# A change to a kernel

A Trainium2 kernel in raw Bass. Each change is traced through the code before it is run; then its result is given, and at the end why.

## The inputs

From the reference program:

~~~python
D_MODEL = 1024
BATCH = 1
SEQ = 512
DEPTH = 1
HEAD_DIM = 64
ATTN_HEADS = 8
ATTN_KV_HEADS = 2
ATTN_GROUP = ATTN_HEADS // ATTN_KV_HEADS
RET_HEADS = 8
ATTN_WIDTH = ATTN_HEADS * HEAD_DIM
KV_WIDTH = ATTN_KV_HEADS * HEAD_DIM
RET_WIDTH = RET_HEADS * HEAD_DIM
MIX_WIDTH = ATTN_WIDTH + RET_WIDTH
IN_PROJ = ATTN_WIDTH + 2 * KV_WIDTH + 4 * RET_WIDTH
WINDOW = 128
BLOCK = 128
RET_CHUNK = 128
ROPE_THETA = 10000.0
D_FF = -(-8 * D_MODEL // (3 * 256)) * 256
EPS = 1e-6
NEG_INF = -1e30
D_FF_2 = 2816
MLSTM_HEADS = 4
MLSTM_DQK = 128
MLSTM_DV = 256
MLSTM_CHUNK = 64
CONV_WIDTH = 4
FOX_HEADS = 16
FOX_DH = 64
FOX_BLOCK = 128
N_MOD = 9
MLSTM_QK = MLSTM_HEADS * MLSTM_DQK
MLSTM_V = MLSTM_HEADS * MLSTM_DV
FOX_W = FOX_HEADS * FOX_DH
MIX_SPLITS = (MLSTM_QK, MLSTM_QK, MLSTM_V, MLSTM_V, MLSTM_HEADS, MLSTM_HEADS, FOX_W, FOX_W, FOX_W, FOX_HEADS, D_MODEL, D_MODEL)
MIX_WIDTH_2 = 2 * MLSTM_QK + 2 * MLSTM_V + 2 * MLSTM_HEADS + 3 * FOX_W + FOX_HEADS + 2 * D_MODEL
def setup_inputs(seed=0):
    out = dict(first_inputs(seed))
    for name, value in second_inputs(seed + 1).items():
        if name != "x":
            out[name + "_2"] = value
    return out
def setup_inputs(seed=0):
    import zlib
    import numpy as np
    out = dict(_drawn_inputs(seed))
    spreads = {}
    factors = {'attn_norm_w': 2.814,
     'q_norm_w': 8.0,
     'k_norm_w': 8.0,
     'attn_sink': 8.0,
     'ret_norm_w': 6.735,
     'ffn_norm_w': 4.19,
     'b_ada_2': 4.579,
     'ffn1_norm_g_2': 8.0,
     'mix_norm_g_2': 8.0,
     'conv_b_2': 64.0,
     'mlstm_norm_g_2': 64.0,
     'fox_q_norm_g_2': 8.0,
     'fox_k_norm_g_2': 8.0,
     'ffn2_norm_g_2': 8.0,
     'conv_w_2': 8.0}
    for name, (base, spread) in spreads.items():
        noise = np.random.default_rng([zlib.crc32(name.encode()), seed]).standard_normal(out[name].shape)
        drawn = base * np.exp(spread * noise) if base else spread * noise
        out[name] = __import__('jax').numpy.asarray(drawn.astype(out[name].dtype))
    for name, factor in factors.items():
        out[name] = (out[name] * factor).astype(out[name].dtype)
    return out
~~~

## The kernel

This version passes the check below. Parts that the changes do not touch are left out, as marked.

~~~python
from contextlib import ExitStack
import numpy as np
import concourse.bass as bass
from concourse import mybir
F32 = mybir.dt.float32
F32R = mybir.dt.float32r
BF16 = mybir.dt.bfloat16
ALU = mybir.AluOpType
ACT = mybir.ActivationFunctionType
AX = mybir.AxisListType
P = 128
S = 512
D = 1024
KC = D // P
NB = S // P
DH = 64
# ... lines 17 to 23 left out
AH = 8
RH = 8
MH = 4
DQK = 128
DV = 256
# ... lines 29 to 35 stand in the diff
TILE = {}
_n = _q = 0
for _name, _count in (("att", N_ATT), ("ret", N_RET), ("out", N_OUT), ("ff0", N_FF), ("down0", N_DOWN),
                      ("ff1", N_FF), ("down1", N_DOWN), ("mlstm", N_MLSTM), ("fox", N_FOX),
# ... lines 40 to 45 left out
for _name, _count in (("attn_norm", KC), ("ffn_norm", KC), ("ffn1_norm", KC), ("mix_norm", KC), ("ffn2_norm", KC),
                      ("q_norm", 1), ("k_norm", 1), ("ret_norm", RH // 2), ("sink", AH), ("decay_f", RH),
                      ("decay_b", RH), ("b_ada", NMOD * KC), ("b_gates", 1), ("b_mlstm", 6 * MH),
# ... lines 49 to 53 left out
PRIMED = ("act_lo", "ada_acc", "evac0", "evac1", "f_qk", "m_conv", "m_nMd", "m_out", "m_qk", "m_turned", "m_values",
          "m_weighted", "m_gated", "m_normed", "m_y", "mg", "mg_lo", "norm_sum", "probs_scaled", "rope_out", "row_split", "ssum",
          "w_lo", "x_lo0", "x_lo1", "y_lo", "yb_lo")
def build(nc, x_in, cols_in, const_in, rel_in, w_in, wd_in, ada_in, c_in, gates_in, out):
    ctx = ExitStack()
    with ctx:
        def sb(name, shape, dt=F32, scope=ctx):
            return scope.enter_context(nc.sbuf_tensor(name, shape, dt))
        sems = {}
        def sem(name):
            if name not in sems:
                sems[name] = ctx.enter_context(nc.semaphore(name))
            return sems[name]
        def primed(count):
            return count + 1
# ... lines 69 to 78 left out
        ident = sb("ident", [P, P])
        ones = sb("ones", [P, P])
# ... lines 81 to 91 left out
        lg = sb("lg", [P, 2 * RH])
# ... lines 93 to 97 left out
        aprod = sb("aprod", [P, 2, S], F32, ffs)
        adaw = sb("adaw", [P, 2, D], F32, ffs)
        crow = sb("crow", [P, D], F32, ffs)
        ffs.close()
# ... lines 102 to 109 stand in the diff
        leconst = sb("leconst", [P, P], F32, abs_)
        rraw = sb("rraw", [P, 2, S], F32, abs_)
        rsq = sb("rsq", [P, S], F32, abs_)
        rr = sb("rr", [P, S], F32, abs_)
        rt = sb("rt", [P, 2, S], F32, abs_)
        qall = sb("qall", [P, AH // 2, S], F32, abs_)
        wqs = sb("wqs", [P, 2, S], F32R, abs_)
        wks = sb("wks", [P, 2, S], F32R, abs_)
# ... lines 118 to 126 stand in the diff
        prob = sb("prob", [P, 2, S], F32, abs_)
        pT = sb("pT", [P, 2, S], F32, abs_)
        rsil = sb("rsil", [P, S], F32, abs_)
        ry = sb("ry", [P, S], F32, abs_)
        kf = ry
        abs_.close()
# ... lines 133 to 188 left out
        bank = [ctx.enter_context(nc.psum_tensor(f"bank{i}", [P, S], F32)) for i in range(8)]
# ... lines 190 to 197 left out
        BESIDE = ((0, 0, 4), (0, 4, 8), (1, 0, 3), (1, 3, 6), (1, 6, 8), (2, 0, 2), (2, 2, 4), (2, 4, 8))
        RET_BESIDE = ((0, 0, 4), (0, 4, 8), (1, 0, 4), (1, 4, 8), (2, 0, 2), (2, 2, 4), (2, 4, 6), (2, 6, 8))
        QT = 1 + AH // 2
        def keys(b):
            return max(0, b - 1), min(NB - 1, b + 1)
        def halves(e):
            return slice(e * DH, e * DH + DH), slice(DH - e * DH, P - e * DH)
        def window(k):
            lo, hi = keys(k % NB)
# ... lines 207 to 209 left out
        def _(sp):
# ... lines 211 to 221 left out
            def load_wide(i, per, n0, k):
                n = n0 - downs_before(n0) + k
                src = w_in[n] if i is None else w_in[bass.ds(i * per + n, 1)].rearrange("a p n -> (a p) n")
# ... lines 225 to 264 left out
        def _(pool):
# ... lines 266 to 271 left out
            def norm_lows(r):
                for c in range(1, KC, 2):
                    pool.wait_ge(sem("x_hi"), KC * r + c + 1)
                    nc.gpsimd.tensor_tensor(xl[:, c, :], tmp[c % 3], xh[:, c, :].bitcast(F32),
                                            ALU.subtract).then_inc(sem("x_lo1"), 1)
# ... lines 277 to 293 left out
        def _(pe):
            def slab(n, s, b, uses, ih, il, chunks, first=True, last=True, ready=None, part=None):
                lo, hi = part or (0, len(chunks))
# ... lines 297 to 300 left out
                for j in range(lo, hi):
# ... lines 302 to 306 left out
                    W = slice(j * P, j * P + P)
                    for a, (w, v) in enumerate(((whi, ih), (whi, il), (wlo, ih))):
                        mm = nc.tensor.matmul(proj[b][:], w[:, s, W], v[:, k, :], start=first and j == 0 and a == 0,
                                              stop=last and j == len(chunks) - 1 and a == 2, skip_group_check=True)
                if hi == len(chunks):
                    mm.then_inc(sem("mm_done"), 1)
            def wide(name, i, per, s, ready=None, ih=xh, il=xl, part=None):
                slab(i * per + (SLAB[name] + s), s % 2, s % 2, i * (per // 2) + (TILE[name] + s) // 2, ih, il,
                     range(KC), ready=ready, part=part)
            def norm_sum(r):
                pe.wait_ge(sem("ssum"), primed(KC * (r + 1)))
                nc.tensor.matmul(bank[4][:], ones[:], ssum[:], start=True, stop=True).then_inc(sem("norm_sum"), 1)
# ... lines 319 to 326 left out
            def transpose_values(src, dst_bank, done):
                for b in range(NB):
                    tr = nc.tensor.transpose(dst_bank[:, b * P:(b + 1) * P], src[:, b * P:(b + 1) * P], ident[:])
                tr.then_inc(sem(done), 1)
            pe.wait_ge(sem("ones"), 1)
            norm_sum(0)
            def sums_and_turn(p):
                pe.wait_ge(sem(f"evac{p % 2}"), primed(p // 2 + 1))
                pe.wait_ge(sem("rope_out"), primed(p))
                nc.tensor.matmul(bank[5][:], blk[:], rsq[:], start=True, stop=True).then_inc(sem("rope_ss"), 1)
                nc.tensor.matmul(bank[6][:], rot[:], rraw[:, p % 2, :], start=True, stop=True).then_inc(sem("rope_rot"), 1)
            def win_scores(t, k):
                e, b = k // NB, k % NB
                lo, hi = keys(b)
                H = slice(e * DH, e * DH + DH)
                if k == 0:
                    pe.wait_ge(sem("q_low"), t * 2 + 2)
# ... lines 344 to 350 stand in the diff
                nc.tensor.matmul(dst[:, 0:W], wqs[:, e, B], wks[:, e, C], start=True, stop=False, skip_group_check=True)
                mm = nc.tensor.matmul(dst[:, 0:W], wqs[H, e, B], wkl[H, C], start=False, stop=False, skip_group_check=True)
                if b > 0:
                    mm = nc.tensor.matmul(dst[:, 0:P], identb[:], geb[:], start=False, stop=b == NB - 1, skip_group_check=True)
                if b < NB - 1:
                    mm = nc.tensor.matmul(dst[:, W - P:W], identb[:], leb[:], start=False, stop=True, skip_group_check=True)
                mm.then_inc(sem("scores"), 1)
            def win_turn(t, k):
# ... lines 359 to 361 left out
                else:
                    pe.wait_ge(sem("rope_out"), primed(t * 2 + QT))
                for j in range(window(k) // P):
                    tr = nc.tensor.transpose(bank[5 + k % 2][:, j * P:(j + 1) * P], prob[:, k % 2, j * P:(j + 1) * P], ident[:])
                tr.then_inc(sem("pT_ready"), 1)
            def win_values(t, k):
                e, b = k // NB, k % NB
                lo, hi = keys(b)
                H = slice(e * DH, e * DH + DH)
                pe.wait_ge(sem("pT_copied"), t * 8 + (k + 1))
                if k == 0:
                    pe.wait_ge(sem("y_lo"), primed(t * 2))
                    pe.wait_ge(sem("vtok"), t + 1)
                for j in range(hi - lo + 1):
                    mm = nc.tensor.matmul(bank[7][H, b * P:(b + 1) * P], vtok[:, lo + j, H], pT[:, k % 2, j * P:(j + 1) * P],
                                          start=j == 0, stop=j == hi - lo, skip_group_check=True)
                mm.then_inc(sem("values"), 1)
            def ret_turn(t, j):
                pe.wait_ge(sem(f"evac{j}"), primed(t * 2 + (TILE["ret"] // 2 + 1)))
                if j == 0:
                    pe.wait_ge(sem("rope_out"), primed(t * 2 + QT))
# ... lines 383 to 405 stand in the diff
                    if k + 2 < 8:
                        win_scores(t, k + 2)
                    if k in (3, 6):
                        ret_turn(t, k // 6)
# ... lines 410 to 429 stand in the diff
                wide("att", 0, 2, p, ready=("x_lo", 0) if p == 0 else None, part=(0, KC // 2))
                if p == 1:
                    pe.wait_ge(sem("const_ready"), 1)
                if p > 0:
                    sums_and_turn(p - 1)
                if p == N_ATT - 1:
                    win_scores(0, 0)
                    win_scores(0, 1)
                wide("att", 0, 2, p, ready=("x_lo", 0) if p == 0 else None, part=(KC // 2, KC))
# ... lines 439 to 442 left out
            mixing_step(AH // 2 - 1, more=False)
            for s, lo, hi in ((0, 0, KC - 1), (1, 0, KC // 2), (0, KC - 1, KC), (1, KC // 2, KC)):
                wide("out", 0, 2, s, ready=("y_lo", 0), ih=yh, il=yl, part=(lo, hi))
            with pe.Fori(0, N_OUT // 2 - 1) as i:
                for s in range(2):
                    wide("out", i, 2, s + 2, ih=yh, il=yl)
# ... lines 449 to 464 left out
            for k in range(KC):
                pe.wait_ge(sem(f"x_lo{k % 2}"), primed(3 * (KC // 2) + k // 2 + 1))
                for a, (w, v) in enumerate(((ghi, xh), (ghi, xl), (glo, xh))):
                    mm = nc.tensor.matmul(bank[4][0:96, :], w[:, k * 96:(k + 1) * 96], v[:, k, :], start=k == 0 and a == 0,
                                          stop=k == KC - 1 and a == 2)
            mm.then_inc(sem("gates"), 1)
# ... lines 471 to 474 left out
            def mlstm_values(hd, b):
# ... lines 476 to 479 left out
                for j in range(3):
                    w = mv[:, b, j * P:(j + 1) * P] if j < 2 else ones[:]
                    mm = nc.tensor.matmul(bank[5 + j][:, b * P:S], w, sT[:, b % 2, 0:S - b * P], start=b == 0, stop=b == NB - 1,
                                          skip_group_check=True)
                mm.then_inc(sem("m_values"), 1)
            def mlstm_head(hd):
# ... lines 486 to 496 left out
                for b in range(NB):
                    tr = nc.tensor.transpose(bank[6][:, b * MH:(b + 1) * MH], arow[:, b * P:(b + 1) * P], ident[0:MH, 0:MH])
                tr.then_inc(sem("m_acol"), 1)
# ... lines 500 to 520 left out
            def fox_scores(t, tt, k):
                e, b = k // NB, k % NB
                H = slice(e * DH, e * DH + DH)
                W = (b + 1) * P
# ... lines 525 to 527 left out
                dst = bank[2 + k % 2]
# ... lines 529 to 531 left out
                nc.tensor.matmul(dst[:, W - P:W], identb[:], leb[:], start=False, stop=True,
                                 skip_group_check=True).then_inc(sem("scores"), 1)
            def fox_turn(t, k):
# ... lines 535 to 537 left out
                for j in range(b + 1):
                    tr = nc.tensor.transpose(bank[5 + k % 2][:, j * P:(j + 1) * P], fprob[:, k % 2, j * P:(j + 1) * P], ident[:])
                tr.then_inc(sem("pT_ready"), 1)
            def fox_values(t, k):
                e, b = k // NB, k % NB
                H = slice(e * DH, e * DH + DH)
# ... lines 544 to 547 left out
                for j in range(b + 1):
                    mm = nc.tensor.matmul(bank[7][H, b * P:(b + 1) * P], fv[:, j, H], fpT[:, k % 2, j * P:(j + 1) * P],
# ... lines 550 to 559 left out
            def fox_pair(i, tt, more=True):
                t = i * 2 + tt
                for k in range(8):
# ... lines 563 to 567 left out
                    j, lo, hi = BESIDE[k]
# ... lines 569 to 607 left out
        def _(act):
# ... lines 609 to 634 left out
            def inverse_root(name, i, src, dst, width):
                nc.scalar.activation(dst, src, ACT.Ln, scale=1.0 / width, bias=epsc[:]).then_inc(sem(name + "_ln"), 1)
                act.wait_ge(sem(name + "_ln"), i + 1)
                nc.scalar.activation(dst, dst, ACT.Exp, scale=-0.5).then_inc(sem(name + "_rstd"), 1)
            def norm(r, shift=None):
# ... lines 640 to 643 left out
                for c in range(KC):
                    act.wait_ge(sem("x_scaled"), KC * r + c + 1)
                    if shift is None:
                        nc.scalar.activation(xh[:, c, :], tmp[c % 3], ACT.Copy).then_inc(sem("x_hi"), 1)
                        continue
                    sh = modc[:, shift * KC + c:shift * KC + c + 1]
                    if c % 2:
                        nc.scalar.activation(tmp[c % 3], tmp[c % 3], ACT.Identity, bias=sh).then_inc(sem("x_shifted"), 1)
                        act.wait_ge(sem("x_shifted"), (r - 2) * (KC // 2) + c // 2 + 1)
                        nc.scalar.activation(xh[:, c, :], tmp[c % 3], ACT.Copy).then_inc(sem("x_hi"), 1)
# ... lines 654 to 656 left out
            act.wait_ge(sem("ones"), 1)
# ... lines 658 to 661 left out
            for dst, at, n in ((ident, 0, P), (blk, P, P), (rot, 2 * P, P), (ge, 3 * P, P), (leconst, 4 * P, P),
                               (cos, 5 * P, S), (sin, 5 * P + S, S)):
                act.dma_start(dst[:], const_in[:, at:at + n]).then_inc(sem("const_in"), 16)
            act.dma_start(rel[:], rel_in).then_inc(sem("rel_in"), 16)
# ... lines 666 to 668 left out
            def rope_tile(p):
                matmuls(p + 1)
                act.wait_ge(sem("rope_out"), primed(max(p - 1, 0)))
                nc.scalar.activation(rsq[:], proj[p % 2][:], ACT.Square)
                nc.scalar.activation(rraw[:, p % 2, :], proj[p % 2][:], ACT.Identity,
                                     scale=c1("q_norm" if p else "k_norm")).then_inc(sem(f"evac{p % 2}"), 1)
                split(0, 2, 0, p + 2, WC)
            def rope_roots(p):
                act.wait_ge(sem("rope_ss"), p + 1)
                if p > 0:
                    act.wait_ge(sem("rope_out"), primed(p))
                inverse_root("rope", p, bank[5][:], rr[:], DH)
            def win_exps(t, k):
# ... lines 682 to 686 left out
                nc.scalar.activation(prob[:, k % 2, 0:window(k)], bank[2 + k % 2][:, 0:window(k)], ACT.Exp, bias=st[:, 1:2],
                                     accum_out=st[:, 2:3]).then_inc(sem("probs"), 1)
                nc.scalar.activation(st[:, 3:4], c1("sink", t + e * (AH // 2)), ACT.Exp,
                                     bias=st[:, 1:2]).then_inc(sem("sink_exp"), 1)
            def win_copy(t, k):
                act.wait_ge(sem("pT_ready"), t * 8 + (k + 1))
                if k >= 2:
# ... lines 694 to 722 stand in the diff
                    win_copy(t, k)
                    if k + 2 < 8:
                        win_exps(t, k + 2)
                    if k == 1:
# ... lines 727 to 740 stand in the diff
                act.preload_act_table(ACT.Silu)
                matmuls(t * 4 + (n + 4))
                nc.scalar.activation(rsil[:], proj[1][:], ACT.Silu).then_inc(sem("evac1"), 1)
                split(t, 4, n, 5, WC)
# ... lines 745 to 751 stand in the diff
                act.wait_ge(sem("ret_ss"), t + 1)
                inverse_root("ret", t, bank[7][:], rr[:], DH)
            act.wait_ge(sem("q_scale"), 1)
            for p in range(QT):
                rope_tile(p)
# ... lines 757 to 769 stand in the diff
            def square_added(r, name, i, s):
                act.wait_ge(sem(f"evac{s}"), primed(i + ((TILE[name] + s) // 2 + 1)))
                square_chunk(r, i * 2 + s, s)
# ... lines 773 to 786 left out
            def ff_step(run, i0):
                def step(i, ahead):
                    for jj in range(2):
# ... lines 790 to 795 left out
                        nc.scalar.activation(chunk(acth, j), aprod[:, jj, :], ACT.Copy).then_inc(sem("act_hi"), 1)
# ... lines 797 to 810 left out
            nc.scalar.activation(zg[:], bank[4][0:96, :], ACT.Identity, bias=c1("b_gates", rows=slice(0, 96))).then_inc(sem("gates_out"), 1)
            nc.scalar.activation(zi[:], bank[4][64:64 + MH, :], ACT.Identity,
                                 bias=c1("b_gates", rows=slice(64, 64 + MH))).then_inc(sem("gates_out"), 1)
            act.wait_ge(sem("g_abs"), 1)
            nc.scalar.activation(zt[0:48, :], zt[0:48, :], ACT.Exp, scale=-1.0).then_inc(sem("g_exp"), 1)
            act.wait_ge(sem("g_exp"), 1)
            nc.scalar.activation(zt[0:48, :], zt[0:48, :], ACT.Ln, bias=ones[0:48, 0:1]).then_inc(sem("g_ln"), 1)
            def place_rows(which, dst, rows, done):
                act.wait_ge(sem("row_split"), primed(3 * which + 3))
                for j in range(3):
                    n = rows.stop - rows.start
                    nc.scalar.activation(dst[32 * j:32 * j + n, :], gsp[rows, j, :], ACT.Copy).then_inc(sem(done), 1)
# ... lines 823 to 828 left out
            def mlstm_weight(hd, b):
# ... lines 830 to 833 left out
                nc.scalar.activation(Dm[:, b % 2, 0:P], nMd[:, b * P:(b + 1) * P], ACT.Exp, bias=a).then_inc(sem("m_D"), 1)
# ... lines 835 to 914 left out
            def fox_exps(t, k):
                W = (k % NB + 1) * P
# ... lines 917 to 921 left out
            def fox_copy(t, k):
                W = (k % NB + 1) * P
# ... lines 924 to 1010 left out
        def _(dve):
# ... lines 1012 to 1014 left out
            def add_square(r, m, k):
                dve.wait_ge(sem("sq"), m + (KC * r + 1))
                dve.wait_ge(sem("ssum"), primed(m + KC * r))
                V.tensor_tensor(ssum[:], ssum[:], sqn[:, k, :], ALU.add).then_inc(sem("ssum"), 1)
# ... lines 1019 to 1022 left out
            def norm(r, weight, shift=None):
                def scaled(c):
                    if c >= 3:
                        dve.wait_ge(sem(f"x_lo{(c - 3) % 2}"), primed(r * (KC // 2) + (c - 3) // 2 + 1))
                    V.scalar_tensor_tensor(tmp[c % 3], chunk(h, c), weight(c), rstd[:], ALU.mult,
                                           ALU.mult).then_inc(sem("x_scaled"), 1)
                def low(c):
                    dve.wait_ge(sem("x_hi"), KC * r + c + 1)
                    sh = 0.0 if shift is None else modc[:, shift * KC + c:shift * KC + c + 1]
                    V.scalar_tensor_tensor(xl[:, c, :], tmp[c % 3], sh, xh[:, c, :].bitcast(F32), ALU.add,
                                           ALU.subtract).then_inc(sem("x_lo0"), 1)
# ... lines 1034 to 1042 left out
            V.memset(ones[:], 1.0).then_inc(sem("ones"), 1)
# ... lines 1044 to 1047 left out
            V.tensor_scalar(lg[:], col[:, COL["decay_f"]:COL["decay_f"] + 2 * RH], -1.0, None, ALU.mult).then_inc(sem("lg"), 1)
            dve.wait_ge(sem("lg"), 1)
            V.tensor_tensor(lg[:], lg[:], col[:, COL["decay_f"]:COL["decay_f"] + 2 * RH], ALU.min).then_inc(sem("lg"), 1)
            V.tensor_scalar(c1("q_norm"), c1("q_norm"), DH ** -0.5, None, ALU.mult).then_inc(sem("q_scale"), 1)
            V.tensor_scalar(col[:, COL["fox_q"]:COL["fox_q"] + FH // 2], col[:, COL["fox_q"]:COL["fox_q"] + FH // 2], DH ** -0.5, None,
                            ALU.mult).then_inc(sem("q_scale"), 1)
# ... lines 1054 to 1058 left out
            def rope_part(p, slot, turned, part):
                if part == 0:
                    dve.wait_ge(sem("rope_rot"), p + 1)
                    dve.wait_ge(sem("rope_out"), primed(p))
                    V.tensor_tensor(rt[:, 0, :], bank[turned][:], sin[:], ALU.mult).then_inc(sem("rope_part"), 1)
                else:
                    V.tensor_tensor(rt[:, 1, :], rraw[:, slot, :], cos[:], ALU.mult).then_inc(sem("rope_part"), 1)
            def normed_rope(p, dst):
                for part in range(2):
                    rope_part(p, p % 2, 6, part)
                dve.wait_ge(sem("rope_part"), p * 2 + 2)
                V.tensor_tensor(rt[:, 0, :], rt[:, 0, :], rt[:, 1, :], ALU.add).then_inc(sem("rope_sum"), 1)
                dve.wait_ge(sem("rope_sum"), p + 1)
                dve.wait_ge(sem("rope_rstd"), p + 1)
                V.tensor_tensor(dst, rt[:, 0, :], rr[:], ALU.mult).then_inc(sem("rope_out"), 1)
            def ret_rope(t, j, part):
                p = t * 2 + (QT + j)
                if part < 2:
                    rope_part(p, j, 4, part)
# ... lines 1078 to 1089 stand in the diff
                    V.tensor_copy(wqs[H, e, :], chunk(qall, t)[H]).then_inc(sem("q_high"), 1)
                for e in range(2):
                    H, other = halves(e)
                    dve.wait_ge(sem("q_high"), t * 2 + (e + 1))
                    V.tensor_tensor(wqs[other, e, :], chunk(qall, t)[H], wqs[H, e, :].bitcast(F32),
                                    ALU.subtract).then_inc(sem("q_low"), 1)
            def window_keys():
                dve.wait_ge(sem("rope_out"), primed(1))
                for e in range(2):
                    H, other = halves(e)
                    V.tensor_copy(wks[other, e, :], kf[H, :])
                    V.tensor_copy(wks[H, e, :], kf[H, :]).then_inc(sem("k_high"), 1)
                for e in range(2):
                    H, other = halves(e)
                    dve.wait_ge(sem("k_high"), e + 1)
                    V.tensor_tensor(wkl[H, :], kf[H, :], wks[H, e, :].bitcast(F32), ALU.subtract)
            def maxima(u, k, width, sink=None):
# ... lines 1107 to 1112 left out
                if sink is not None:
                    V.tensor_scalar(st[:, 1:2], st[:, 0:1], sink, -1.0, ALU.max, ALU.mult).then_inc(sem("negmax"), 1)
                else:
                    V.tensor_scalar(st[:, 1:2], st[:, 0:1], -1.0, None, ALU.mult).then_inc(sem("negmax"), 1)
            def win_maxima(t, k):
                maxima(t * 8, k, window(k), c1("sink", t + (k // NB) * (AH // 2)))
            def win_scale(t, k):
                st = stat[:, k % 2, :]
                W = window(k)
                dve.wait_ge(sem("sink_exp"), t * 8 + (k + 1))
                V.tensor_tensor(st[:, 4:5], st[:, 2:3], st[:, 3:4], ALU.add).then_inc(sem("den"), 1)
                dve.wait_ge(sem("den"), t * 8 + (k + 1))
                V.reciprocal(st[:, 5:6], st[:, 4:5]).then_inc(sem("rden"), 1)
                dve.wait_ge(sem("rden"), t * 8 + (k + 1))
# ... lines 1127 to 1139 stand in the diff
                    if k > 1:
                        win_scale(t, k)
                    if k + 2 < 8:
                        win_maxima(t, k + 2)
                    if k == 2:
                        ret_decay_logs(t)
                    if 4 <= k < 7:
                        ret_rope(t, 0, k - 4)
                    if k == 7:
# ... lines 1149 to 1170 stand in the diff
                    win_scale(t + 1, 1)
                dve.wait_ge(sem("ret_rstd"), t + 1)
                V.tensor_tensor(ry[:], bank[4][:], rr[:], ALU.mult).then_inc(sem("ret_normed"), 1)
                dve.wait_ge(sem("ret_normed"), t + 1)
                V.scalar_tensor_tensor(ry[:], ry[:], c1("ret_norm", t), rsil[:], ALU.mult, ALU.mult).then_inc(sem("ret_y"), 1)
                dve.wait_ge(sem("ret_y"), t + 1)
                V.tensor_copy(chunk(yh, t * 2 + 1), ry[:]).then_inc(sem("ret_y_hi"), 1)
                dve.wait_ge(sem("ret_y_hi"), t + 1)
# ... lines 1179 to 1184 stand in the diff
                    win_maxima(0, 1)
                    win_scale(0, 0)
                normed_rope(p, qall[:, p - 1, :] if p else kf[:])
                if p == QT - 1:
                    win_scale(0, 1)
                if p == 0:
                    window_keys()
                if p == 1:
# ... lines 1193 to 1198 stand in the diff
            def add_tile(name, per, r, gate, i, s):
                m = i * 2 + s
                matmuls(i * (2 * per) + (SLAB[name] + per * (s + 1)))
                V.scalar_tensor_tensor(chunk(h, m), proj[s][:], gate(m), chunk(h, m), ALU.mult,
                                       ALU.add).then_inc(sem(f"evac{s}"), 1)
# ... lines 1204 to 1211 left out
            def ff_product(run, i, i0, jj):
# ... lines 1213 to 1216 left out
                V.tensor_tensor(aprod[:, jj, :], proj[1][:], gsil[:, jj, :], ALU.mult).then_inc(sem("evac1"), 1)
            def ff_low(run, i, i0, jj):
                j = i * 2 + (2 * i0 + jj)
                dve.wait_ge(sem("act_hi"), j + (run * FC + 1))
                V.tensor_tensor(chunk(actl, j), aprod[:, jj, :], chunk(acth, j).bitcast(F32),
                                ALU.subtract).then_inc(sem("act_lo"), 1)
            def ada_parts(v, ks):
                for k in ks:
                    dve.wait_ge(sem(f"ada_in{k % 2}"), v * (KC * 8) + (k // 2 * 16 + 16))
                    W = adaw[:, k % 2, :]
                    V.scalar_tensor_tensor(W, W, 1.0, crow[:], ALU.mult, ALU.mult,
                                           accum_out=modc[:, bass.ds(v * KC + k, 1)]).then_inc(sem("ada_acc"), 1)
# ... lines 1229 to 1244 left out
            V.tensor_tensor(modc[:], modc[:], col[:, COL["b_ada"]:COL["b_ada"] + NMOD * KC], ALU.add).then_inc(sem("mod"), 1)
            dve.wait_ge(sem("mod"), 1)
            for r, name in enumerate(("ffn1_norm", "mix_norm", "ffn2_norm")):
                sc = modc[:, (3 * r + 1) * KC:(3 * r + 2) * KC]
                V.scalar_tensor_tensor(scl[:, r * KC:(r + 1) * KC], sc, 1.0, col[:, COL[name]:COL[name] + KC], ALU.add,
                                       ALU.mult).then_inc(sem("mod_cols"), 1)
                V.tensor_scalar(gat[:, r * KC:(r + 1) * KC], modc[:, (3 * r + 2) * KC:(3 * r + 3) * KC], 1.0 if r == 1 else 0.5, None,
                                ALU.mult).then_inc(sem("mod_cols"), 1)
# ... lines 1253 to 1267 left out
            V.tensor_tensor(glo[:], gates_raw[:], ghi[:].bitcast(F32), ALU.subtract).then_inc(sem("gates_split"), 1)
# ... lines 1269 to 1314 left out
            def mlstm_head(hd, more=True):
# ... lines 1316 to 1319 left out
                for b in range(NB):
                    W = S - b * P
# ... lines 1322 to 1361 left out
            def fox_scale(t, k):
                st = stat[:, k % 2, :]
                W = (k % NB + 1) * P
# ... lines 1365 to 1367 left out
                V.tensor_scalar(fprob[:, k % 2, 0:W], fprob[:, k % 2, 0:W], st[:, 5:6], None,
                                ALU.mult).then_inc(sem("probs_scaled"), 1)
            def fox_normed(p, par, j):
                dve.wait_ge(sem("f_rstd"), p * 2 + (j + 1))
                V.scalar_tensor_tensor((fq, fk)[j][:, par, :], fraw[:, j, :], c1(("fox_q", "fox_k")[j], p), frs[:, j, :], ALU.mult,
                                       ALU.mult).then_inc(sem("f_qk"), 1)
            def fox_pair(i, tt, more=True):
# ... lines 1375 to 1387 left out
                V.tensor_tensor(chunk(ybl, t), bank[7][:], chunk(ybh, t).bitcast(F32), ALU.subtract).then_inc(sem("yb_lo"), 1)
# ... lines 1389 to 1399 left out
            def branch(m, j):
# ... lines 1401 to 1403 left out
                V.tensor_tensor(br[:, j, :], proj[1][:], sg[:, j, :], ALU.mult).then_inc(sem("evac1"), 1)
            def merged(m):
                dve.wait_ge(sem("evac1"), primed(m * 2 + (TILE["merge"] // 2 + 2)))
                dve.wait_ge(sem("mg_lo"), primed(m))
                V.tensor_tensor(mg[:, 0, :], br[:, 0, :], br[:, 1, :], ALU.add).then_inc(sem("mg"), 1)
                dve.wait_ge(sem("mg_hi"), m + 1)
                V.tensor_tensor(chunk(mgl, m), mg[:, 0, :], chunk(mgh, m).bitcast(F32), ALU.subtract).then_inc(sem("mg_lo"), 1)
            dve.wait_ge(sem("evac1"), primed(TILE["merge"] // 2 + 1))
            dve.wait_ge(sem("mg_sig"), 2)
            V.tensor_tensor(br[:, 0, :], br[:, 0, :], sg[:, 0, :], ALU.mult).then_inc(sem("mg_first"), 1)
# ... lines 1414 to 1424 left out
def constants():
    p = np.arange(P)
    ident = np.eye(P, dtype=np.float32)
    blk = (p[:, None] // DH == p[None, :] // DH).astype(np.float32)
    rot = np.zeros((P, P), np.float32)
    for o in range(P):
        if o % DH < DH // 2:
            rot[o + DH // 2, o] = -1.0
        else:
            rot[o - DH // 2, o] = 1.0
    ge = np.where(p[None, :] >= p[:, None], 0.0, NEG).astype(np.float32)
    le = np.where(p[None, :] <= p[:, None], 0.0, NEG).astype(np.float32)
# ... lines 1437 to 1444 stand in the diff
    return const, rel, sel
def kernel(**inputs):
    import concourse.bacc as bacc
    from concourse.bass_utils import run_bass_kernel_spmd
    a = {k: np.asarray(v) for k, v in inputs.items()}
    def tile(w, cols):
        w = w[:, cols]
        return w.reshape(-1, P, w.shape[1]).transpose(1, 0, 2).reshape(P, -1)
    def tiles(w):
        return [tile(w, slice(m * P, (m + 1) * P)) for m in range(w.shape[1] // P)]
# ... lines 1455 to 1457 left out
    pair = [np.r_[t * DH:(t + 1) * DH, (t + 4) * DH:(t + 5) * DH] for t in range(AH // 2)]
    kv0 = AH * DH
    att = [tile(w_in, c) for c in (slice(kv0, kv0 + P), *pair, slice(kv0 + P, kv0 + 2 * P))]
    r0 = kv0 + 2 * P
    RW = RH * DH
    ret = [tile(w_in, slice(r0 + j * RW + t * P, r0 + j * RW + (t + 1) * P)) for t in range(RH // 2) for j in range(4)]
# ... lines 1464 to 1483 left out
    for at, c in gate_rows:
# ... lines 1485 to 1490 left out
    const, rel, sel = constants()
# ... lines 1492 to 1514 left out
~~~

## The check

Each version is built for the chip and then run in the instruction-level simulator with its race detector on. The run must end, and the outputs must be finite and agree with the reference within bounds. A version can fail by a data race, a semaphore race, a deadlock, NaN or inf, wrong values, a read of memory that it has not written, or a refusal by the build. The simulator fills memory that was never written with NaN and refuses most reads of bytes that still belong to an earlier tile. The race detector takes semaphore waits and drains, with what follows from them, as order. Queue order serves between TensorE's matmuls and transposes, except in the row-tile case below; on another engine it does not order a compute instruction's write after an earlier compute instruction's read, whatever the distance. It also counts as data races, when nothing orders them, two engines on one PSUM bank and 32-partition quadrant, reads included; two matmuls from different row tiles of one tiling mode into one bank and quadrant; and two Pool instructions in which different Q7 cores both read or both write the same 16 partitions, the cores being counted from each operand's start partition. A wait on an engine's compute instruction covers its earlier compute instructions. Most reads of SBUF or PSUM bytes last written under another tensor's name are refused, padding included.

## Change 1, to the kernel above

~~~diff
--- before.py
+++ after.py
@@ -29,7 +29,7 @@
 FH = 16
 CONV = 4
 NMOD = 9
-REL = S + (NB - 1) * P
+NREL = 4 * P + 2 + S
 N_ATT, N_RET, N_OUT, N_FF, N_DOWN = 6, 16, 8, 2 * FC, 16
 N_MLSTM, N_FOX, N_MERGE = 6 * MH, 24, 32
 SLAB = {}
@@ -102,8 +102,13 @@
         abs_ = ExitStack()
         yh = sb("yh", [P, KC, S], F32R, abs_)
         yl = sb("yl", [P, KC, S], F32R, abs_)
-        decay = sb("decay", [P, 2 * REL], F32, abs_)
-        rel = sb("rel", [P, 2 * S], F32, abs_)
+        band = sb("band", [P, 2 * P], F32, abs_)
+        rel = sb("rel", [P, NREL], F32, abs_)
+        xi = sb("xi", [P, RH * P], F32, abs_)
+        zeta = sb("zeta", [P, 2 * RH], F32, abs_)
+        gam = sb("gam", [P, RH], F32, abs_)
+        gpat = sb("gpat", [P, S], F32, abs_)
+        lgp = sb("lgp", [P, RH], F32, abs_)
         cos = sb("cos", [P, S], F32, abs_)
         sin = sb("sin", [P, S], F32, abs_)
         rot = sb("rot", [P, P], F32, abs_)
@@ -118,9 +123,9 @@
         wkl = sb("wkl", [P, S], F32R, abs_)
         rqf = sb("rqf", [P, S], F32, abs_)
         rkf = sb("rkf", [P, S], F32, abs_)
-        rks = sb("rks", [P, 2, S], F32R, abs_)
-        rqs = sb("rqs", [P, 2, S], F32R, abs_)
-        rql = sb("rql", [P, S], F32R, abs_)
+        kz = sb("kz", [P, NB, 2, P], F32, abs_)
+        rst = sb("rst", [P, S + 4], F32, abs_)
+        qx = sb("qx", [P, 2, S], F32, abs_)
         rvtok = sb("rvtok", [P, NB, P], F32, abs_)
         vraw = sb("vraw", [P, S], F32, abs_)
         vtok = sb("vtok", [P, NB, P], F32, abs_)
@@ -344,7 +349,7 @@
                 if k >= 2:
                     pe.wait_ge(sem("probs"), t * 8 + (k - 1))
                 elif not isinstance(t, int) or t > 0:
-                    pe.wait_ge(sem("ret_decayed"), t * 8 + (k - 1))
+                    pe.wait_ge(sem("ret_decayed"), t * 2 + (k - 1))
                 dst = bank[2 + k % 2]
                 W = window(k)
                 B, C = slice(b * P, (b + 1) * P), slice(lo * P, (hi + 1) * P)
@@ -383,23 +388,44 @@
                 else:
                     pe.wait_ge(sem("rope_part"), t * 4 + (2 * QT + 1))
                 nc.tensor.matmul(bank[4][:], rot[:], rraw[:, j, :], start=True, stop=True).then_inc(sem("rope_rot"), 1)
-            def ret_scores(t, k):
-                e, b = k // NB, k % NB
-                H = slice(e * DH, e * DH + DH)
-                if k >= 2:
-                    pe.wait_ge(sem("ret_decayed"), t * 8 + (k - 1))
-                B = slice(b * P, (b + 1) * P)
-                nc.tensor.matmul(bank[2 + k % 2][:], rks[:, e, B], rqs[:, e, :], start=True, stop=False, skip_group_check=True)
-                nc.tensor.matmul(bank[2 + k % 2][:], rks[H, e, B], rql[H, :], start=False, stop=True,
-                                 skip_group_check=True).then_inc(sem("ret_scores"), 1)
-            def ret_values(t, k):
-                e, b = k // NB, k % NB
-                H = slice(e * DH, e * DH + DH)
-                pe.wait_ge(sem("ret_decayed"), t * 8 + (k + 1))
-                if k == 0:
-                    pe.wait_ge(sem("vtok"), t + 2)
-                nc.tensor.matmul(bank[4][H, :], rvtok[:, b, H], prob[:, k % 2, :], start=b == 0, stop=b == NB - 1,
-                                 skip_group_check=True).then_inc(sem("ret_values"), 1)
+            def ret_keys_turn(t):
+                pe.wait_ge(sem("rope_out"), primed(t * 2 + (QT + 2)))
+                for b in range(NB):
+                    tr = nc.tensor.transpose(bank[5][:, b * P:(b + 1) * P], rkf[:, b * P:(b + 1) * P], ident[:])
+                tr.then_inc(sem("ret_kT"), 1)
+            def ret_scores():
+                for b in range(NB):
+                    for e in range(2):
+                        H, B = slice(e * DH, e * DH + DH), slice(b * P, (b + 1) * P)
+                        mm = nc.tensor.matmul(bank[2 + e][:, B], rkf[H, B], rqf[H, B], start=True, stop=True, skip_group_check=True)
+                        if b == NB - 1:
+                            mm.then_inc(sem("ret_scores"), 1)
+            def ret_states(t):
+                pe.wait_ge(sem("ret_kz"), t * 2 + 2)
+                pe.wait_ge(sem("vtok"), t + 2)
+                kv = bank[6][:].rearrange("p (e n b) -> p e n b", e=2, b=NB)
+                for e in range(2):
+                    for b in range(NB):
+                        mm = nc.tensor.matmul(kv[:, e, :, b], kz[:, b, e, :], rvtok[:, b, e * DH:e * DH + DH], start=True, stop=True,
+                                              skip_group_check=True)
+                mm.then_inc(sem("ret_kv"), 1)
+            def ret_inner(t):
+                pe.wait_ge(sem("ret_decayed"), t * 2 + 2)
+                for b in range(NB):
+                    for e in range(2):
+                        H, B = slice(e * DH, e * DH + DH), slice(b * P, (b + 1) * P)
+                        nc.tensor.matmul(bank[4][H, B], rvtok[:, b, H], prob[:, e, B], start=b == 0, stop=False, skip_group_check=True)
+            def ret_cross(t):
+                pe.wait_ge(sem("ret_qx"), t * 4 + 4)
+                pe.wait_ge(sem("ret_state"), t * 2 + 2)
+                for c in range(NB):
+                    rows = slice(DH if c == 0 else 0, DH if c == NB - 1 else P)
+                    for e in range(2):
+                        H, C = slice(e * DH, e * DH + DH), slice(c * P, (c + 1) * P)
+                        at = 1 + e * NB * DH + c
+                        mm = nc.tensor.matmul(bank[4][H, C], rst[rows, at:at + NB * (DH - 1) + 1:NB], qx[rows, e, C], start=False,
+                                              stop=c == NB - 1, skip_group_check=True)
+                mm.then_inc(sem("ret_values"), 1)
             def mixing_step(t, more=True):
                 for k in range(8):
                     win_turn(t, k)
@@ -410,20 +436,18 @@
                     j, lo, hi = RET_BESIDE[k]
                     wide("ret", t, 4, j, part=(lo, hi))
                     win_values(t, k)
-                wide("ret", t, 4, 3, part=(0, 6))
+                ret_keys_turn(t)
+                ret_scores()
                 pe.wait_ge(sem("evac0"), primed(t * 2 + (TILE["ret"] // 2 + 2)))
-                pe.wait_ge(sem("rope_out"), primed(t * 2 + (QT + 2)))
                 transpose_values(vraw, bank[4], "vT")
-                wide("ret", t, 4, 3, part=(6, KC))
-                pe.wait_ge(sem("ret_low"), t * 4 + 4)
-                ret_scores(t, 0)
-                ret_scores(t, 1)
-                for k in range(8):
-                    ret_values(t, k)
-                    if k + 2 < 8:
-                        ret_scores(t, k + 2)
-                    elif more:
-                        win_scores(t + 1, k - 6)
+                wide("ret", t, 4, 3, part=(0, 5))
+                ret_states(t)
+                ret_inner(t)
+                wide("ret", t, 4, 3, part=(5, KC))
+                if more:
+                    win_scores(t + 1, 0)
+                    win_scores(t + 1, 1)
+                ret_cross(t)
                 pe.wait_ge(sem("ret_sq"), t + 1)
                 nc.tensor.matmul(bank[7][:], blk[:], rsq[:], start=True, stop=True).then_inc(sem("ret_ss"), 1)
             for p in range(N_ATT):
@@ -694,29 +718,26 @@
                     act.wait_ge(sem("values"), t * 8 + (k - 1))
                 nc.scalar.activation(pT[:, k % 2, 0:window(k)], bank[5 + k % 2][:, 0:window(k)],
                                      ACT.Copy).then_inc(sem("pT_copied"), 1)
-            def ret_decays(t, e):
+            def ret_bands(t):
                 act.wait_ge(sem("decay_log"), t * 4 + 4)
-                at, lo, hi = e * REL, S - P, S
-                fwd = lg[:, bass.ds(t * 2 + e, 1)]
-                bwd = lg[:, bass.ds(t * 2 + (RH + e), 1)]
-                nc.scalar.activation(decay[:, at:at + lo], rel[:, S:S + lo], ACT.Exp, scale=bwd)
-                nc.scalar.activation(decay[:, at + hi:at + REL], rel[:, P:S], ACT.Exp, scale=fwd)
-                nc.scalar.activation(decay[:, at + lo:at + hi], decay[:, at + lo:at + hi], ACT.Exp).then_inc(sem("decay"), 1)
+                nc.scalar.activation(band[:], band[:], ACT.Exp).then_inc(sem("decay"), 1)
+            def ret_query_decays(t):
+                for d in range(2):
+                    at = (t * 2 + d) * P
+                    nc.scalar.activation(xi[:, at:at + P], rel[:, (2 + d) * P:(3 + d) * P], ACT.Exp,
+                                         scale=lgp[:, d * 4 + t:d * 4 + t + 1]).then_inc(sem("ret_consts"), 1)
+            def ret_key_decays():
+                for d in range(2):
+                    H = slice(d * DH, d * DH + DH)
+                    nc.scalar.activation(zeta[:, d * RH:(d + 1) * RH], lg[:, d * RH:(d + 1) * RH], ACT.Exp,
+                                         scale=rel[:, 4 * P + d:4 * P + d + 1]).then_inc(sem("ret_consts"), 1)
+                    nc.scalar.activation(gam[H, :], lg[H, d * RH:(d + 1) * RH], ACT.Exp, scale=float(P)).then_inc(sem("ret_consts"), 1)
             def ret_tile(t, j):
                 matmuls(t * 4 + (SLAB["ret"] + j + 1))
                 act.wait_ge(sem("rope_out"), primed(t * 2 + QT))
                 nc.scalar.activation(rraw[:, j, :], proj[j][:], ACT.Copy,
                                      scale=DH ** -0.5 if j else 1.0).then_inc(sem(f"evac{j}"), 1)
                 split(t, 4, SLAB["ret"], j + 2, WC)
-            def ret_highs(t, j):
-                act.wait_ge(sem("rope_out"), primed(t * 2 + (QT + j + 1)))
-                for e in range(2):
-                    H, other = halves(e)
-                    if j == 0:
-                        nc.scalar.activation(rqs[other, e, :], rqf[H, :], ACT.Copy)
-                        nc.scalar.activation(rqs[H, e, :], rqf[H, :], ACT.Copy).then_inc(sem("ret_high"), 1)
-                    else:
-                        nc.scalar.activation(rks[H, e, :], rkf[H, :], ACT.Copy).then_inc(sem("ret_high"), 1)
             def mixing_step(t, more=True):
                 n = SLAB["ret"]
                 for k in range(8):
@@ -727,14 +748,12 @@
                         ret_tile(t, 0)
                     if k == 3:
                         ret_tile(t, 1)
-                    if k in (4, 5):
-                        ret_decays(t, k - 4)
-                ret_highs(t, 0)
+                    if k == 4:
+                        ret_bands(t)
                 act.wait_ge(sem("values"), t * 8 + 8)
                 nc.scalar.activation(chunk(yh, t * 2), bank[7][:], ACT.Copy).then_inc(sem("y_hi"), 1)
                 matmuls(t * 4 + (n + 3))
                 nc.scalar.activation(vraw[:], proj[0][:], ACT.Copy).then_inc(sem("evac0"), 1)
-                ret_highs(t, 1)
                 split(t, 4, n, 4, WC)
                 act.wait_ge(sem("vT"), t + 2)
                 nc.scalar.activation(rvtok[:].rearrange("p b n -> p (b n)"), bank[4][:], ACT.Copy).then_inc(sem("vtok"), 1)
@@ -745,7 +764,7 @@
                 act.preload_act_table_set("natural_log_exp_and_others")
                 if more:
                     win_exps(t + 1, 0)
-                act.wait_ge(sem("ret_values"), t * 8 + 8)
+                act.wait_ge(sem("ret_values"), t + 1)
                 nc.scalar.activation(rsq[:], bank[4][:], ACT.Square).then_inc(sem("ret_sq"), 1)
                 if more:
                     win_exps(t + 1, 1)
@@ -757,13 +776,18 @@
                 if p == QT - 1:
                     win_exps(0, 0)
                 rope_roots(p)
+                if p == 0:
+                    act.wait_ge(sem("rel_in"), 16)
+                    act.wait_ge(sem("lgp"), 2)
+                    ret_key_decays()
+                else:
+                    ret_query_decays(p - 1)
             matmuls(N_ATT)
             nc.scalar.activation(vraw[:], proj[1][:], ACT.Copy).then_inc(sem("evac1"), 1)
             split(0, 2, 0, N_ATT + 1, WC)
             win_exps(0, 1)
             act.wait_ge(sem("vT"), 1)
             nc.scalar.activation(vtok[:].rearrange("p b n -> p (b n)"), bank[4][:], ACT.Copy).then_inc(sem("vtok"), 1)
-            act.wait_ge(sem("rel_in"), 16)
             with act.Fori(0, AH // 2 - 1) as t:
                 mixing_step(t)
             mixing_step(AH // 2 - 1, more=False)
@@ -1078,12 +1102,32 @@
                 else:
                     dve.wait_ge(sem("rope_part"), p * 2 + 2)
                     V.tensor_tensor((rqf, rkf)[j][:], rt[:, 0, :], rt[:, 1, :], ALU.add).then_inc(sem("rope_out"), 1)
-            def ret_lows(t, j):
+            def ret_queries(t):
+                dve.wait_ge(sem("rope_out"), primed(t * 2 + (QT + 1)))
                 for e in range(2):
-                    H, other = halves(e)
-                    dve.wait_ge(sem("ret_high"), t * 4 + (2 * j + e + 1))
-                    src, high, dst = ((rqf, rqs, rql[H, :]), (rkf, rks, rks[other, e, :]))[j]
-                    V.tensor_tensor(dst, src[H, :], high[H, e, :].bitcast(F32), ALU.subtract).then_inc(sem("ret_low"), 1)
+                    H = slice(e * DH, e * DH + DH)
+                    for d in range(2):
+                        at = xi[:, bass.ds(t * (2 * P) + d * P, P)][H].unsqueeze(1).to_broadcast([DH, NB, P])
+                        V.tensor_tensor(qx[d * DH:d * DH + DH, e, :].rearrange("p (b n) -> p b n", b=NB),
+                                        rqf[H, :].rearrange("p (b n) -> p b n", b=NB), at, ALU.mult).then_inc(sem("ret_qx"), 1)
+            def ret_keys(t):
+                dve.wait_ge(sem("ret_kT"), t + 1)
+                for d in range(2):
+                    z = zeta[:, bass.ds(t * 2 + d * RH, 2)].unsqueeze(1).unsqueeze(3).to_broadcast([P, NB, 2, DH])
+                    V.tensor_tensor(kz[:, :, :, d * DH:d * DH + DH], bank[5][:].rearrange("p (b e n) -> p b e n", b=NB, e=2), z,
+                                    ALU.mult).then_inc(sem("ret_kz"), 1)
+            def ret_decayed(t, e):
+                dve.wait_ge(sem("ret_scores"), t * 2 + (e + 1))
+                D = band[:, e * P:(e + 1) * P].unsqueeze(1).to_broadcast([P, NB, P])
+                V.tensor_tensor(prob[:, e, :].rearrange("p (b n) -> p b n", b=NB), bank[2 + e][:].rearrange("p (b n) -> p b n", b=NB),
+                                D, ALU.mult).then_inc(sem("ret_decayed"), 1)
+            def ret_scans(t):
+                dve.wait_ge(sem("ret_g"), t * 2 + 2)
+                dve.wait_ge(sem("ret_kv"), t + 1)
+                F, B = slice(0, DH), slice(DH, P)
+                V.tensor_tensor_scan(rst[F, 2:S + 2], gpat[F, :], bank[6][F, :], 0.0, ALU.mult, ALU.add).then_inc(sem("ret_state"), 1)
+                V.tensor_tensor_scan(rst[B, S - 1::-1], gpat[B, ::-1], bank[6][B, ::-1], 0.0, ALU.mult,
+                                     ALU.add).then_inc(sem("ret_state"), 1)
             def queries(t):
                 for e in range(2):
                     H, other = halves(e)
@@ -1127,13 +1171,17 @@
                 V.tensor_scalar(prob[:, k % 2, 0:W], prob[:, k % 2, 0:W], st[:, 5:6], None,
                                 ALU.mult).then_inc(sem("probs_scaled"), 1)
             def ret_decay_logs(t):
-                bands = [decay[:, e * REL + S - P:e * REL + S] for e in range(2)]
+                bands = [band[:, e * P:(e + 1) * P] for e in range(2)]
                 for e in range(2):
                     V.tensor_scalar(bands[e], rel[:, 0:P], lg[:, bass.ds(t * 2 + e, 1)], None,
                                     ALU.mult).then_inc(sem("decay_log"), 1)
                 for e in range(2):
+                    at = slice(e * NB * DH, (e + 1) * NB * DH)
+                    V.tensor_scalar(gpat[:, at], rel[:, 4 * P + 2 + at.start:4 * P + 2 + at.stop], gam[:, bass.ds(t * 2 + e, 1)], None,
+                                    ALU.mult).then_inc(sem("ret_g"), 1)
+                for e in range(2):
                     dve.wait_ge(sem("decay_log"), t * 4 + 2)
-                    V.scalar_tensor_tensor(bands[e], rel[:, 2 * S - P:2 * S], lg[:, bass.ds(t * 2 + (RH + e), 1)], bands[e], ALU.mult,
+                    V.scalar_tensor_tensor(bands[e], rel[:, P:2 * P], lg[:, bass.ds(t * 2 + (RH + e), 1)], bands[e], ALU.mult,
                                            ALU.add).then_inc(sem("decay_log"), 1)
             def mixing_step(t, more=True):
                 for k in range(8):
@@ -1149,22 +1197,16 @@
                         ret_rope(t, 1, 0)
                 for part in (1, 2):
                     ret_rope(t, 1, part)
-                ret_lows(t, 0)
                 dve.wait_ge(sem("y_hi"), t + 1)
                 V.tensor_tensor(chunk(yl, t * 2), bank[7][:], chunk(yh, t * 2).bitcast(F32), ALU.subtract).then_inc(sem("y_lo"), 1)
-                ret_lows(t, 1)
+                ret_queries(t)
+                ret_keys(t)
+                dve.wait_ge(sem("decay"), t + 1)
+                for e in range(2):
+                    ret_decayed(t, e)
+                ret_scans(t)
                 if more:
                     queries(t + 1)
-                dve.wait_ge(sem("decay"), t * 2 + 2)
-                for k in range(8):
-                    e, b = k // NB, k % NB
-                    at = e * REL + S - P - b * P
-                    dve.wait_ge(sem("ret_scores"), t * 8 + (k + 1))
-                    if k >= 2:
-                        dve.wait_ge(sem("ret_values"), t * 8 + (k - 1))
-                    V.tensor_tensor(prob[:, k % 2, :], bank[2 + k % 2][:], decay[:, at:at + S],
-                                    ALU.mult).then_inc(sem("ret_decayed"), 1)
-                if more:
                     win_maxima(t + 1, 0)
                     win_scale(t + 1, 0)
                     win_maxima(t + 1, 1)
@@ -1179,6 +1221,10 @@
                 V.tensor_tensor(chunk(yl, t * 2 + 1), ry[:], chunk(yh, t * 2 + 1).bitcast(F32),
                                 ALU.subtract).then_inc(sem("y_lo"), 1)
             dve.wait_ge(sem("lg"), 2)
+            for e in range(2):
+                H = slice(e * DH, e * DH + DH)
+                V.tensor_copy(lgp[H, :].rearrange("p (d t) -> p d t", d=2), lg[H, :].rearrange("p (d t e) -> p d t e", d=2, e=2)[:, :, :, e]
+                              ).then_inc(sem("lgp"), 1)
             for p in range(QT):
                 if p == QT - 1:
                     win_maxima(0, 0)
@@ -1193,6 +1239,7 @@
                     dve.wait_ge(sem("rope_out"), primed(2))
                     queries(0)
             dve.wait_ge(sem("rel_in"), 16)
+            dve.wait_ge(sem("ret_consts"), 12)
             with dve.Fori(0, AH // 2 - 1) as t:
                 mixing_step(t)
             mixing_step(AH // 2 - 1, more=False)
@@ -1437,8 +1484,14 @@
     inv = (np.float32(10000.0) ** (-np.arange(0, DH, 2, dtype=np.float32) / np.float32(DH))).astype(np.float32)
     ang = inv[p % (DH // 2)][:, None] * np.arange(S, dtype=np.float32)[None, :]
     const = np.concatenate([ident, blk, rot, ge, le, np.cos(ang), np.sin(ang)], 1).astype(np.float32)
-    diff = np.arange(REL)[None, :] - (REL - S) - p[:, None]
-    rel = np.concatenate([np.maximum(diff, 0)[:, S - P:], np.maximum(-diff, 0)[:, :S]], 1).astype(np.float32)
+    diff = p[None, :] - p[:, None]
+    every = np.ones((P, 1))
+    resets = np.ones((P, S // NB, NB))
+    resets[:DH, :, 0] = 0.0
+    resets[DH:, :, NB - 1] = 0.0
+    rel = np.concatenate([np.maximum(diff, 0), np.maximum(-diff, 0), every * (p + 1), every * (P - p), (P - 1 - p)[:, None], p[:, None],
+                          resets.reshape(P, S)], 1).astype(np.float32)
+    assert rel.shape == (P, NREL)
     sel = np.zeros((P, FH), np.float32)
     for g in range(FH):
         sel[[g, 32 + g, 64 + g], g] = -1.0
~~~

### Trace

1. Hunks in order.
- Sizes: `REL` becomes `NREL` = 1026.
- SBUF: `decay`, `rks`, `rqs`, `rql` go; `band`, `xi`, `zeta`, `gam`, `gpat`, `lgp`, `kz`, `rst`, `qx` arrive, and `rel` is 1026 wide.
- PE: `ret_decayed` wait rescaled; `ret_keys_turn` (bank 5), `ret_scores` (banks 2, 3), `ret_states` (bank 6), `ret_inner` and `ret_cross` (bank 4); step reordered.
- ACT: `ret_bands`, `ret_query_decays`, `ret_key_decays` added; `ret_highs` removed; `ret_values` wait is `t + 1`; `rel_in` wait moved earlier.
- DVE: `ret_queries`, `ret_keys`, `ret_decayed`, `ret_scans`, `gpat` products, `lgp` copies, `ret_consts` wait.
- Host: `rel` rebuilt.

2. Space. Old floats: 1792 + 1024 + 2560 = 5376. New: 256 + 1026 + 1024 + 16 + 8 + 512 + 8 + 1024 + 516 + 1024 = 5414. Growth is 152 bytes plus padding. The total cannot be formed. Six more semaphore names arise net; the full list is not printed.

3. Constants. `rel` widths: 4·128 + 1 + 1 + 512 = 1026, as asserted. `lgp[H]` for half e takes lg[d, t, e], so `scale=lgp[:, d*4+t]` is head 2t+e. `ret_consts` increments: p=0 gives 4, p=1..4 give 2 each, total 12, which DVE awaits. `lgp` gets 2, awaited by ACT before its first use, after DVE waited `lg` 2, so `lg` is covered too. `gam`, `zeta`, `xi` are complete before the DVE loop.

4. Is the mathematics right? Forward: query i has i+1, key j has 127-j, sum 128+i-j. Backward: 128-i plus j. Band: rows are keys, columns are queries, diff = column - row. All agree with distances.

5. Scan indices. Bank 6 holds index e·256 + 4n + b. Forward `rst[F, 2:S+2]` puts j at j+2; backward `rst[B, S-1::-1]` puts j at j. `ret_cross` reads 1 + 256e + c + 4n: forward j has b=c-1, backward j has b=c+1. At c=0 only rows 64..127 are read, at c=3 only rows 0..63, so no wrong chunk is used. The resets, zero at b=0 forward and b=3 backward, stop carry between columns n.

6. Does any read meet unwritten `rst`? F is written at 2..513; the reads there run from 2 (c=1) to 512 (c=3, e=1, 260+252). B is written at 0..511; the reads run from 1 to 511 (c=2, e=1, 259+252). None does. `kz` and `qx` are filled by both d values.

7. Bank 5. `ret_keys_turn` follows `win_values(t, 7)`, which awaited `pT_copied` 8t+8, so ACT's reads of banks 5 and 6 are over. `rope_out` 2t+QT+2 covers `rkf` and `rqf`, and DVE's read of bank 4 in `rope_part`, which protects the value transposes. The next writer, `win_turn(t+1, 0)`, has its waits partly left out; DVE issues its scale after `ret_keys` and the scans.

8. Banks 2 and 3. Their earlier readers finished before `pT_copied` 8t+8. e=0 uses rows 0..63 into bank 2 and e=1 rows 64..127 into bank 3, so the row tiles do not share a bank. Could the two `ret_scores` increments swap? The Trainium skill's TensorE page says matmuls start and complete in program order. The detector's row-tile exception leaves a little doubt, because the wait for e=0 accepts the first count.

9. `win_scores(t+1, k)` waits on `ret_decayed` 2(t+1)+k-1: 2t+1 for k=0, 2t+2 for k=1, exactly the reads of banks 2 and 3. For t=0: 1 and 2; for t=2: 5 and 6.

10. `prob`. `ret_decayed` waits on `ret_scores`, later on PE than the last `win_turn`, so the transposes have read. The next ACT writer depends on the maxima of scores issued after `ret_inner`; the lines inside `maxima` and `win_exps` are left out.

11. Bank 4 accumulation. Can a start flag lose sums? `ret_inner` starts only at b=0 for each half, clearing that half's quadrants; b=1..3 find clear bits and overwrite. `ret_cross` then adds. The PSUM page's zero-region rule gives exactly this. ACT's copy out of bank 4 is covered by `vtok` t+2 in `ret_states`.

12. Row tiles in `ret_cross`. c=0 uses rows 64..127 and c=3 rows 0..63, both into bank 4, same quadrants, with no wait between. c=1 and c=2 take all 128 rows of the same column tiles; they overlap both row tiles, so queue order carries c=0 before c=1 and c=2 before c=3. This is the closest approach to a race.

13. Bank 6. `ret_states` uses start everywhere with stride 4; starts clear bits, not data, so earlier columns survive. `ret_kv` t+1 precedes the scans. Each scan has one PSUM and one SBUF input, which is legal.

14. Same-engine reuse on DVE: `gpat`, `band`, `qx`, `rst`, `rqf` are read at t and rewritten at t+1. The chain `ret_state`, `ret_qx` and `ret_decayed` to PE, `ret_values` to ACT, `ret_sq`, `ret_ss`, `ret_rstd` to DVE closes these. `kz` is closed by `ret_kv`. In `ret_decay_logs` the second pass awaits 4t+2, ACT awaits 4t+4, DVE awaits `decay` t+1.

15. Removed waits. ACT lost `rope_out` in `ret_highs`; `ret_tile(t+1)` still awaits primed(2t+2+QT) before rewriting `rraw`. PE lost `ret_low`; bank 7's read by DVE for `y_lo` is now covered by `ret_kz`, issued later.

16. Deadlock? PE awaits `ret_kz`; DVE needs `ret_kT`, issued already. `ret_decayed` needs `ret_scores` and `decay`, both earlier. `ret_scans` needs `ret_kv`, before PE's wait for `ret_decayed`. `q_low` for t+1 follows the scans, which need nothing later. ACT reaches `vT` without needing tile 3. No cycle. At t=3 `more=False` skips only the lookahead.

17. Operands. `ret_queries` inputs both start at partition 0 or 64. `z` has three free dimensions, within the 3-D patterns. Reversed slices and `to_broadcast` depend on the builder, on which the Trainium skill does not say.

18. Forecast: no fault is established. The riskiest access is `ret_cross` at c=3 against c=0 in bank 4, closed by the full-row matmuls of c=1 and c=2 between them (`rows = slice(...)`). Residual risks are the detector's view of row tiles and the reversed slices. The version is expected to pass.

Verdict before the run: it passes the check (chance of passing: 77 in 100).

### Result

The version failed with a data race.

~~~text
PsumBankConflict: PSUM bank conflict (core 0): PE WRITE(bank4) and the earlier PE WRITE(bank4) both use PSUM bank 4, partitions 0-31, and nothing orders them: the earlier instruction is PE instruction #365 and engine PE is only synchronized with PE instructions through #340. PSUM collision: two Tensor Engine matmuls from different row tiles (stationary operands at SBUF partitions 64 and 0, tiling mode 64x64) write the same PSUM bank quadrant (partitions 0-63 and 0-63) without ordering. The PE array runs different row tiles of one tiling mode concurrently; on trn2 this is NRT error 1004 (PSUM_COLLISION) at 4 or more fp32 columns per matmul and silently wrong sums at 1-2 columns.
Prior Instruction I-1160 :  PE Matmult wait:S[ret_state]>=R[PE_tmp_1108] out=[dt.float32@bank4_set:[[512, 64], [1, 128]]] in=[dt.float32@qx_set+65536:[[1024, 64], [1, 128]], dt.float32@rst_set+33025:[[516, 64], [4, 64]]] start_tensor_calc=False stop_tensor_calc=False tile_size=(64, 64) tile_position=(64, 0) 
Current Instruction I-1166 :  PE Matmult out=[dt.float32@bank4_set+384:[[512, 64], [1, 128]]] in=[dt.float32@qx_set+384:[[1024, 64], [1, 128]], dt.float32@rst_set+4:[[516, 64], [4, 64]]] start_tensor_calc=False stop_tensor_calc=True tile_size=(64, 64) tile_position=(0, 0) 
~~~

## Trying a fix

PE #365, current I-1166, is `ret_cross` at c=3, e=0: bank 4 offset 384, rows 0..63, tile position (0, 0). The prior I-1160 is c=0, e=0: rows 64..127, position (64, 0), carrying the `ret_state` wait. Both are 64x64 tiles writing partitions 0-63. The changed line `rows = slice(...)` makes the two row tiles. PE is synchronized only through #340, and c=1 and c=2 add no wait; the full-row matmuls between do not supply the order that step 12 assumed. A repair can make c=3 wait for completion of c=0. A semaphore does so without feeding wrong chunk states or unwritten `rst` to full-row matmuls. `ret_scores` puts its row tiles in separate banks, and `ret_decayed` 2t+2 precedes the next use of bank 3, so neither needs it.

~~~diff
--- before.py
+++ after.py
@@ -421,4 +421,6 @@
                 for c in range(NB):
                     rows = slice(DH if c == 0 else 0, DH if c == NB - 1 else P)
+                    if c == NB - 1:
+                        pe.wait_ge(sem("ret_first"), t + 1)
                     for e in range(2):
                         H, C = slice(e * DH, e * DH + DH), slice(c * P, (c + 1) * P)
@@ -426,4 +428,6 @@
                         mm = nc.tensor.matmul(bank[4][H, C], rst[rows, at:at + NB * (DH - 1) + 1:NB], qx[rows, e, C], start=False,
                                               stop=c == NB - 1, skip_group_check=True)
+                    if c == 0:
+                        mm.then_inc(sem("ret_first"), 1)
                 mm.then_inc(sem("ret_values"), 1)
             def mixing_step(t, more=True):
~~~

The c=0, e=1 matmul gives one increment per step, and its completion covers e=0 too. PE awaits t+1 before both c=3 matmuls, so both column halves are ordered. The increment is issued before the wait, so no cycle forms. SBUF is unchanged and one semaphore is added, whose total cannot be counted from the print. The larger risk is a hidden fault after `ret_cross` or in a later step, especially reuse of banks 5 and 6 behind left-out waits. Chance of passing: 80 in 100.

The patched version passed the check.

The pass confirms that PE's own wait on `ret_first` orders c=3 behind c=0 for both halves, and that the added semaphore fits; the patched version was not run on a chip. It cures the fault. One label in the try is wrong: in the message PE #365 is the earlier instruction, I-1160 at c=0, and not the current one, I-1166 at c=3. It gives up only the freedom to issue c=3 before c=0 has completed. The feared hidden fault did not appear in this check. The remark on banks 5 and 6 rests on left-out lines. No printed place needs the same mend.

## Why change 1 failed

The deciding rule stands in the check and in the Trainium skill's PSUM page: different row tiles may not access one PSUM bank at once, and software must order them; disjoint columns do not help. Before the change `ret_values` read all 128 rows of `rvtok` and `prob`, so no 64-row tile accumulated into bank 4. The failure shown is the simulator's; whether the full-row matmuls between the two would separate them on trn2 was not run, so harm there is unclear.

The trace in hindsight. Step 12 found the exact pair and closed it wrongly: "they overlap both row tiles, so queue order carries c=0 before c=1 and c=2 before c=3". The failed run shows that the checker does not take that bridge, and the check states "Queue order serves between TensorE's matmuls and transposes, except in the row-tile case below". The printed loop had no `wait_ge` inside it. Step 18 then rested the pass on the bridge, although it listed the detector's view as a residual risk. The e=1 matmuls at c=0 and c=3 form the same kind of pair on partitions 64 to 127, which was not reported; the one wait covers them too.

Step 8 kept a doubt over `ret_scores`. Its row tiles write separate banks 2 and 3, and those lines stand unchanged in the patched version. The recounted sums in steps 2, 3, 5 and 6 hold.

To carry over. When a change trims a matmul's contraction rows by loop index, list each operand's start row and size against its output bank and quadrant. Two different row tiles of one mode there need order from a semaphore wait or a drain, directly or through what follows from it; full-row matmuls between them do not count as order for the checker.
